# A change to a kernel

A Trainium2 kernel in raw Bass. Each change is traced through the code before it is run; then its result is given, and at the end why.

## The inputs

From the reference program:

~~~python
D_MODEL = 2048
BATCH = 1
SEQ = 256
DEPTH = 1
CHUNK = 64
D_MIX = D_MODEL
D_LRU = D_MIX // 2
N_LRU_HEADS = 8
LRU_HEAD_DIM = D_LRU // N_LRU_HEADS
D_SC = D_MIX - D_LRU
N_SC_GROUPS = 16
SC_GROUP_DIM = D_SC // N_SC_GROUPS
LRU_CONV_W = 4
SC_CONV_W = 3
RG_C = 8.0
D_FF = 5632
EPS = 1e-6
D_IN = 2 * D_LRU + 3 * D_SC
kernel_name = "hybrid_rglru_shortconv_macaron_block"
_drawn_inputs = setup_inputs
def setup_inputs(seed: int = 0) -> dict:
    key = jax.random.key(seed)
    ks = jax.random.split(key, 32)
    f32 = jnp.float32
    def nrm(k, shape, fan_in):
        return jax.random.normal(k, shape, f32) * (fan_in ** -0.5)
    def gain(k, shape):
        return 1.0 + 0.05 * jax.random.normal(k, shape, f32)
    L = DEPTH
    u = jax.random.uniform(ks[20], (L, D_LRU), f32, 0.9, 0.999)
    a0 = u ** (1.0 / RG_C)
    lam = jnp.log(a0) - jnp.log1p(-a0)
    return {
        "x": jax.random.normal(ks[0], (BATCH, SEQ, D_MODEL), f32),
        "ffn1_pre_g": gain(ks[1], (L, D_MODEL)),
        "ffn1_w_gate": nrm(ks[2], (L, D_MODEL, D_FF), D_MODEL),
        "ffn1_w_up": nrm(ks[3], (L, D_MODEL, D_FF), D_MODEL),
        "ffn1_w_down": nrm(ks[4], (L, D_FF, D_MODEL), D_FF),
        "ffn1_post_g": gain(ks[5], (L, D_MODEL)),
        "mix_pre_g": gain(ks[6], (L, D_MODEL)),
        "w_in": nrm(ks[7], (L, D_MODEL, D_IN), D_MODEL),
        "lru_conv_w": nrm(ks[8], (L, LRU_CONV_W, D_LRU), LRU_CONV_W),
        "lru_conv_b": 0.01 * jax.random.normal(ks[9], (L, D_LRU), f32),
        "lru_w_r": nrm(ks[10], (L, N_LRU_HEADS, LRU_HEAD_DIM, LRU_HEAD_DIM), LRU_HEAD_DIM),
        "lru_b_r": 0.01 * jax.random.normal(ks[11], (L, N_LRU_HEADS, LRU_HEAD_DIM), f32),
        "lru_w_i": nrm(ks[12], (L, N_LRU_HEADS, LRU_HEAD_DIM, LRU_HEAD_DIM), LRU_HEAD_DIM),
        "lru_b_i": 0.01 * jax.random.normal(ks[13], (L, N_LRU_HEADS, LRU_HEAD_DIM), f32),
        "lru_lambda": lam,
        "sc_conv_w": nrm(ks[14], (L, SC_CONV_W, D_SC), SC_CONV_W),
        "w_out": nrm(ks[15], (L, D_MIX, D_MODEL), D_MIX),
        "mix_post_g": gain(ks[16], (L, D_MODEL)),
        "ffn2_pre_g": gain(ks[17], (L, D_MODEL)),
        "ffn2_w_gate": nrm(ks[18], (L, D_MODEL, D_FF), D_MODEL),
        "ffn2_w_up": nrm(ks[19], (L, D_MODEL, D_FF), D_MODEL),
        "ffn2_w_down": nrm(ks[21], (L, D_FF, D_MODEL), D_FF),
        "ffn2_post_g": gain(ks[22], (L, D_MODEL)),
    }
def setup_inputs(seed=0):
    import zlib
    import numpy as np
    out = dict(_drawn_inputs(seed))
    spreads = {}
    factors = {'lru_conv_b': 3.309, 'lru_b_r': 64.0, 'lru_b_i': 52.549, 'ffn2_post_g': 3.577}
    for name, (base, spread) in spreads.items():
        noise = np.random.default_rng([zlib.crc32(name.encode()), seed]).standard_normal(out[name].shape)
        drawn = base * np.exp(spread * noise) if base else spread * noise
        out[name] = __import__('jax').numpy.asarray(drawn.astype(out[name].dtype))
    for name, factor in factors.items():
        out[name] = (out[name] * factor).astype(out[name].dtype)
    return out
~~~

## The kernel

This version passes the check below. Parts that the changes do not touch are left out, as marked.

~~~python
import concourse.bass as bass
from concourse import mybir
from contextlib import ExitStack
P = 128
TOK = 2
W = 512
GK = 2
SLOTS = 4
EPS = 1e-6
def hybrid_block_kernel(nc, x, f1_pre, f1_wg, f1_wu, f1_wd, f1_post, mix_pre, w_in, conv_w, conv_b,
                        w_r, b_r, w_i, b_i, lam, sc_w, w_out, mix_post, f2_pre, f2_wg, f2_wu, f2_wd,
                        f2_post, out):
# ... lines 13 to 15 left out
    D, F = f1_wg.shape[1], f1_wg.shape[2]
    DIN = w_in.shape[2]
    DL = lam.shape[1]
    HEADS = w_r.shape[1]
    TAPS_A, TAPS_B = conv_w.shape[1], sc_w.shape[1]
    T = TOK * P
    KD, KF = D // P, F // P
    MC = W // P
    NC = D // W
    FC = F // W
    JC = DL // W
    GP, GF = KD // GK, KF // GK
# ... lines 28 to 39 stand in the diff
    before, uses, last_use, count = [], [], [None] * SLOTS, [0] * SLOTS
    for g, s in enumerate(slots):
        before.append(last_use[s])
        count[s] += 1
        uses.append(count[s])
        last_use[s] = g
    class Place:
        def __init__(self, g0, it=0, stride=0):
            self.g0, self.it, self.stride = g0, it, stride
        def slot(self, j):
            return slots[self.g0 + j]
        def count(self, j):
            return self.it * self.stride + (self.g0 + j + 1)
# ... lines 53 to 60 left out
    PAIRS = (FC - 1) // 2
    HALVES = 2 * PAIRS
    UNITS = HALVES * GP
    SEVEN = (0, 2, 4, 6)
    NS = len(SEVEN)
    B21, B22, B11, B12 = range(4)
    U2, V4, V3 = range(3)
    M1, M6, M7, XB, M5, M4, M2, M3 = range(8)
# ... lines 69 to 76 left out
    FORMS = [slice(FORM[p, name], FORM_END, 6) for p, name in ((0, "D1"), (1, "D1"), (1, "D2"), (0, "S1"), (0, "S2"), (0, "S4"))]
    FORMS.insert(1, slice(FORM[0, "D2"], n_forms))
    NF = len(FORMS)
    ROUNDS = TOK + 2 * TOK * PAIRS
# ... lines 81 to 91 stand in the diff
    def rows(w):
        return w[0].rearrange("(k p) n -> p k n", p=P)
# ... lines 94 to 96 left out
    keep = nc.dram_tensor("resid_keep", [P, TOK, D], f32, kind="Internal").ap()
    ctx = ExitStack()
    with ctx:
        def sb(name, shape, dt=f32):
            return ctx.enter_context(nc.sbuf_tensor(name, shape, dt))
        def sem(name):
            return ctx.enter_context(nc.semaphore(name))
        ring_at = (nc.sbuf_base + 31) // 32 * 32
        raw = sb("raw", [P, SLOTS, GK, W])
# ... lines 106 to 110 left out
        gpost = sb("gpost", [P, D])
# ... lines 112 to 128 left out
        first = (nc.sbuf_base + 31) // 32 * 32
        region_at = first + (ring_at - first) % line
# ... lines 131 to 138 left out
        hT_all, o = at("hT_all", [P, 2, KF, T], 0, f32r)
        hT_hi, hT_lo, o = hT_all[:, 0], hT_all[:, 1], o // 2
        hT32, _ = at("hT32", [P, KF, T], o)
# ... lines 142 to 148 left out
        def over(name, shape, dt, place):
            return nc.alloc_sbuf_tensor_at(name, shape, dt, offset=place)
        ring = 4 * SLOTS * GK * W
        resid_at = ring_at + 3 * ring + 2 * 4 * KD * T
        u_raw = [over(f"u_raw{n}", [P, 2, 4, W], f32, a) for n, a in enumerate((ring_at, resid_at))]
        u_lo = [over(f"u_lo{n}", [P, 2, 4, W], f32r, a) for n, a in enumerate((ring_at, resid_at))]
        u_hi = [over(f"u_hi{n}", [P, 2, 4, W], f32r, a) for n, a in enumerate((ring_at + 2 * ring, ring_at + ring))]
# ... lines 156 to 178 stand in the diff
            return ring_of[p % 4 // 2][:, p % 2]
        def half(q):
# ... lines 181 to 183 left out
        o = 4 * KD * T
# ... lines 185 to 202 left out
        def bank(n, width=W, start=0):
            if isinstance(n, int):
                return ps[:, n * W + start:n * W + start + width]
            return ps[:, ds(n * W + start, width)]
        def columns(n, width=W):
            return slice(n * width, n * width + width) if isinstance(n, int) else ds(n * width, width)
        def part(t):
            return slice(t * P, t * P + P)
        raw_full = [sem(f"raw_full{s}") for s in range(SLOTS)]
        hi_ready = sem("hi_ready")
        lo_ready = sem("lo_ready")
        w_used = sem("w_used")
        tok0_done = sem("tok0_done")
# ... lines 216 to 218 left out
        heads_in, gpost_in = sem("heads_in"), sem("gpost_in")
# ... lines 220 to 224 left out
        fg_done = sem("fg_done")
# ... lines 226 to 238 left out
        hT_lo_done = sem("hT_lo_done")
# ... lines 240 to 260 left out
        unit_used = sem("unit_used")
# ... lines 262 to 265 left out
        evac = sem("evac")
        act_ready = sem("act_ready")
        pair_hid = sem("pair_hid")
        hT_out = sem("hT_out")
# ... lines 270 to 272 left out
        d_full = [sem(f"d_full{n}") for n in range(4)]
        d_hi_done, d_lo_done, d_used = sem("d_hi_done"), sem("d_lo_done"), sem("d_used")
        d_pair, d_sums = sem("d_pair"), sem("d_sums")
        dsum_hi_done, dsum_lo_done = sem("dsum_hi_done"), sem("dsum_lo_done")
        d_form, d_form_hi, d_form_lo = sem("d_form"), sem("d_form_hi"), sem("d_form_lo")
        n1_done, n1_out = sem("n1_done"), sem("n1_out")
        n6_done, n7_done = sem("n6_done"), sem("n7_done")
# ... lines 280 to 291 stand in the diff
            return lin(q, GP, UNITS * f + p + 1)
        def seven_count(f, q, n):
            return lin(q, NS, NS * HALVES * f + n + 1 - (f + 1))
        def sums_count(f, q, n):
            return lin(q, 2 * NS, 2 * (NS * HALVES * f + n + 1 - (f + 1)))
# ... lines 297 to 333 left out
        def _(sync):
            def load(pl, j, src):
                s = pl.slot(j)
# ... lines 337 to 344 stand in the diff
                    sync.dma_start(small_b[row:row + n, :], a).then_inc(small_b_in, 16)
                    row += n
# ... lines 347 to 352 left out
            def load_chunk(pl, w, c, js):
                for j in js:
                    load(pl, j, w[:, GK * j:GK * j + GK, columns(c)])
            def ffn(f):
                up, down = starts[f"up{f + 1}"], starts[f"down{f + 1}"]
                w_gate, w_up, w_down = ffn_w[f]
                for j in range(GP):
                    load_chunk(Place(up), w_gate, 0, [j])
                    for k in (X_LOADS[j] if f == 0 else ()):
                        t, c = BLOCKS[k]
                        sync.dma_start(resid[:, t, columns(c)], x_v[:, t, columns(c)]).then_inc(x_in[k], 16)
                if f == 0:
                    load_small_b()
                for j in range(GP):
                    load_chunk(Place(up + GP), w_up, 0, [j])
# ... lines 368 to 370 left out
                load_half(f, w_gate, (0, 0))
                with sync.Fori(0, PAIRS - 1) as it:
# ... lines 373 to 407 stand in the diff
                        sync.wait_ge(d_used, d_count(f, DS[-1]))
                        load_gain((f1_post, f2_post)[f], 2 * W)
            def load_half(f, w, q):
                it, c = q
                for p in range(GP):
                    if q[1] == 0 and p < 4:
                        old = Place(starts[f"up{f + 1}"])
                        if p < 2:
                            sync.wait_ge(lo_ready, old.count(2 * GP - 3 + 2 * p))
# ... lines 417 to 490 left out
                def form(name, p):
                    return xf32[:, FORM[p, name]:FORM_END:6, 1]
                def tile(p, k, t):
                    return x32[:, 2 * p + k:KD:4, part(t)]
                base = NF * f
                pool.tensor_tensor(form("D1", 0), tile(0, 1, 0), tile(0, 1, 1), ALU.subtract).then_inc(form_sum, 1)
                pool.tensor_tensor(xf32[:, FORM[0, "D2"], 1], x32[:, 0, part(0)], x32[:, 0, part(1)], ALU.subtract
                                   ).then_inc(form_sum, 1)
                pool.tensor_tensor(form("D1", 1), tile(1, 1, 0), tile(1, 1, 1), ALU.subtract).then_inc(form_sum, 1)
                pool.tensor_tensor(form("D2", 1), tile(1, 0, 0), tile(1, 0, 1), ALU.subtract).then_inc(form_sum, 1)
                pool.tensor_tensor(form("S1", 0), tile(0, 1, 1), tile(0, 0, 1), ALU.add).then_inc(form_sum, 1)
                pool.wait_ge(form_sum, base + 5)
                pool.tensor_tensor(form("S2", 0), form("S1", 0), tile(0, 1, 0), ALU.subtract).then_inc(form_sum, 1)
                pool.wait_ge(form_sum, base + 6)
                pool.tensor_tensor(form("S4", 0), tile(0, 0, 0), form("S2", 0), ALU.subtract).then_inc(form_sum, 1)
# ... lines 506 to 529 left out
        def _(act):
# ... lines 531 to 533 left out
            sc.activation(act_g[:, 0, 0:1], power[:, 0:1], ACT.Copy).then_inc(table_in, 1)
            act.wait_ge(table_in, 1)
            def split(pl, j):
                s = pl.slot(j)
                act.wait_ge(raw_full[s], pl.loaded(j))
                if not pl.first(j):
                    act.wait_ge(w_used, pl.freed(j))
                sc.copy(w_hi[:, s], raw[:, s]).then_inc(hi_ready, 1)
            def bank_square(n, t, out=act_g):
                sc.activation(out[:, t], bank(n * 2 + t), ACT.Square,
                              accum_out=sums[:, 0, t, (slice(n, n + 1) if isinstance(n, int) else ds(n, 1))]
# ... lines 545 to 553 stand in the diff
            def block_hi(r, k):
                t, c = BLOCKS[k]
                act.wait_ge(blk_xp, NBLK * r + k + 1)
                for m in range(MC):
                    f = MC * c + m
                    ins = sc.activation(xT_hi[:, f, part(t)], bank(2 * c + t, P, m * P), ACT.Copy,
                                        scale=cst[:, r * KD + f:r * KD + f + 1])
                ins.then_inc(blk_hi, 1)
# ... lines 562 to 676 left out
            def hidden_hi(f, b):
                r = ROUNDS * f + (TOK if b == 0 else TOK + 2 * TOK * ((b + 1) // 2))
                act.wait_ge(hT_out, r)
                tiles = slice(MC * b, MC * b + MC)
                sc.copy(hT_hi[:, tiles], hT32[:, tiles]).then_inc(hT_hi_done, 1)
            def summed_chunks(g0, n_groups, hook):
                with act.Fori(0, NC - 1) as it:
                    pl = Place(g0 + n_groups, it, n_groups)
                    for j in range(n_groups):
                        if j == hook:
                            act.wait_ge(w_used, pl.count(-1))
# ... lines 688 to 690 left out
            def ffn(f):
                up, down = starts[f"up{f + 1}"], starts[f"down{f + 1}"]
# ... lines 693 to 695 left out
                with act.Fori(0, PAIRS - 1) as it:
# ... lines 697 to 763 stand in the diff
                if q:
# ... lines 765 to 767 left out
                for t in range(TOK):
                    sc.activation(hid[:, t], bank(2 * (q % 2) + t), ACT.Copy, scale=rstd[:, 1, t:t + 1]
# ... lines 770 to 839 left out
        def _(dve):
# ... lines 841 to 846 left out
            def split(pl, j):
                s = pl.slot(j)
                dve.wait_ge(hi_ready, pl.count(j))
                ve.tensor_tensor(w_lo[:, s], raw[:, s], w_hi[:, s].bitcast(f32), ALU.subtract
                                 ).then_inc(lo_ready, 1)
            def gain_bank(d, n, t):
                dve.wait_ge(sq_done, n * TOK + (TOK * NC * d + t + 1))
                dve.wait_ge(gpost_in, 16 * ((1, 3, 4)[d] + (d != 1 and n >= 2)))
                out = kept(n)[:, t] if d != 1 and n < 2 else bank(n * 2 + t)
                ve.tensor_tensor(out, bank(n * 2 + t), gpost[:, columns(n)], ALU.mult).then_inc(fg_done, 1)
# ... lines 857 to 900 left out
            def pre_norm(r):
# ... lines 902 to 904 left out
                ve.tensor_scalar(mean[:, 1, :], tot[:, 1, :], 1 / D, EPS, ALU.mult, ALU.add).then_inc(mean_pre, 1)
            def hidden(f):
                dve.wait_ge(w_used, starts[f"up{f + 1}"] + 2 * GP)
# ... lines 908 to 911 left out
            def pair_hidden(f, q, t):
                dve.wait_ge(act_ready, lin(q, 1, TOK * PAIRS * f + t))
                dve.wait_ge(evac, lin(q, EVAC, EVAC * (HALVES * f + 1)))
                ve.scalar_tensor_tensor(out=half(q)[t][:], in0=half(q)[t][:], scalar=rstd[:, 1, t:t + 1],
# ... lines 916 to 921 stand in the diff
            def form_lo_of(f, *ns):
                for n in ns:
# ... lines 924 to 926 left out
                    ve.tensor_tensor(xf[:, FORMS[n], 1], xf32[:, FORMS[n], 1], xf[:, FORMS[n], 0].bitcast(f32),
                                     ALU.subtract).then_inc(form_lo, 1)
# ... lines 929 to 1026 left out
            def ffn(f):
                up, down = starts[f"up{f + 1}"], starts[f"down{f + 1}"]
# ... lines 1029 to 1033 left out
                if f == 0:
                    softplus("end")
                with dve.Fori(0, PAIRS - 1) as it:
                    half_steps(f, (it, 1))
                    half_steps(f, (it, 2))
# ... lines 1039 to 1081 stand in the diff
                    add_rest(f, t, 2)
                for t in range(TOK):
# ... lines 1084 to 1103 stand in the diff
                ve.tensor_tensor(xg[:, :, n, 1], xg32[:, :, n, 1], xg[:, :, n, 0].bitcast(f32), ALU.subtract
                                 ).then_inc(d_form_lo, 1)
            def down_lo(f, p):
                n = d_place(p)
                dve.wait_ge(d_hi_done, d_count(f, p))
                if p in DS:
                    dve.wait_ge(d_sums, 2 * ds_count(f, p))
                ve.tensor_tensor(d_lo[n][:], d_raw[n][:], d_hi[n][:].bitcast(f32), ALU.subtract).then_inc(d_lo_done, 1)
            def down_pair(f, p):
                b = d_raw[d_place(p)]
                dve.wait_ge(d_full[p % 4], d_loaded(f, p))
                ve.tensor_tensor(b[:, B12], b[:, B11], b[:, B12], ALU.add).then_inc(d_pair, 1)
# ... lines 1116 to 1125 stand in the diff
                                 ALU.subtract).then_inc(d_sums, 1)
# ... lines 1127 to 1153 stand in the diff
                    dve.wait_ge(small_xp, 2)
                    ve.tensor_copy(cst[:, KD:], bank(7, NB)).then_inc(cst_ready, 1)
# ... lines 1156 to 1283 left out
        def _(pe):
            te = nc.tensor
            def products(pl, j, hi, lo, kt, t, dst, start, stop):
                s = pl.slot(j)
                for k in range(GK):
                    xh, xl = hi[:, kt + k, part(t)], lo[:, kt + k, part(t)]
                    te.matmul(dst, xh, w_hi[:, s, k], start=start and k == 0, stop=False)
                    te.matmul(dst, xh, w_lo[:, s, k], start=False, stop=False)
                    last = te.matmul(dst, xl, w_hi[:, s, k], start=False, stop=stop and k == GK - 1)
                return last
            def group(pl, j, hi, lo, jk, n_groups, banks):
                pe.wait_ge(lo_ready, pl.count(j))
                for t in range(TOK):
                    last = products(pl, j, hi, lo, GK * jk, t, banks[t], jk == 0, jk == n_groups - 1)
                last.then_inc(w_used, 1)
# ... lines 1299 to 1370 left out
            def three(dst, xs, hi, lo, start, stop):
                te.matmul(dst, xs[0], hi, start=start, stop=False)
                te.matmul(dst, xs[0], lo, start=False, stop=False)
                return te.matmul(dst, xs[1], hi, start=False, stop=stop)
# ... lines 1375 to 1378 left out
                def form(name):
                    n = FORM[p, name]
                    return xf[:, n, 0], xf[:, n, 1]
                def raw_of(b):
                    return unit(u_hi, p)[:, b], unit(u_lo, p)[:, b]
                def plain(m, x1, b1, x2, b2):
                    three(bank(m), x1, *raw_of(b1), c == 0 and p == 0, False)
                    return three(bank(m), x2, *raw_of(b2), False, p == GP - 1)
# ... lines 1387 to 1408 left out
                def sum_of(b):
                    return t_hi[u][:, b], t_lo[:, u, b]
# ... lines 1411 to 1454 left out
            def ffn(f):
                up, down = starts[f"up{f + 1}"], starts[f"down{f + 1}"]
# ... lines 1457 to 1465 left out
                with pe.Fori(0, PAIRS - 1) as it:
                    half_steps(f, (it, 1))
# ... lines 1468 to 1537 stand in the diff
                        if r and t == 1 and j == SLOTS + 3:
# ... lines 1539 to 1545 stand in the diff
                    if t == 0:
                        last.then_inc(tok0_done, 1)
# ... lines 1548 to 1619 left out
~~~

## The check

Each version is built for the chip and then run in the instruction-level simulator with its race detector on. The run must end, and the outputs must be finite and agree with the reference within bounds. A version can fail by a data race, a semaphore race, a deadlock, NaN or inf, wrong values, a read of memory that it has not written, or a refusal by the build. The simulator fills memory that was never written with NaN and refuses most reads of bytes that still belong to an earlier tile.

## Change 1, to the kernel above

~~~diff
--- before.py
+++ after.py
@@ -28,12 +28,9 @@
     assert x.shape == (1, T, D) and DIN == 5 * DL and 2 * DL == D and JC == 2 and HEADS == DL // P
     assert GP == 2 * SLOTS and GF == 22 and NC == 4
     four = [j % SLOTS for j in range(GP)]
-    short = 2 * (SLOTS - 1)
-    odd = [j % (SLOTS - 1) for j in range(short)] + [j % SLOTS for j in range(GF - short)]
-    rest = [(j + 2) % SLOTS for j in range(GF)]
     slots, starts = [], {}
-    for name, n, pattern in (("up1", 2, four), ("down1", 1, odd + rest + four), ("in", 5 * JC, four),
-                             ("out", NC, four), ("up2", 2, four), ("down2", 1, odd + rest + four)):
+    for name, n, pattern in (("up1", 2, four), ("down1", 1, four), ("in", 5 * JC, four),
+                             ("out", NC, four), ("up2", 2, four), ("down2", 1, four)):
         starts[name] = len(slots)
         slots += pattern * n
     starts["end"] = len(slots)
@@ -81,11 +78,15 @@
     EVAC = 7
     assert FC == 2 * PAIRS + 1 and SEVEN == (0, 2, 4, 6) and NS % 2 == 0
     DU = GF - SLOTS
-    DS = tuple(range(2, DU, 2))
-    ND = len(DS)
+    NU = GF + DU
+    KK = list(range(GF)) + [GF - 2, GF - 1]
+    for k in range(SLOTS, GF - 2, 2):
+        KK += [k + 1, k]
+    DS = tuple(g for g, k in enumerate(KK) if k % 2 == 0 and (8 if g < GF else SLOTS) <= k < GF - 2)
+    ND, NF_D = len(DS), (GF - 2 - SLOTS) // 2
     N1, N5, N6, N7, N2, N4, N3, N8 = range(8)
     S1, S2, S4, D1 = range(4)
-    assert GF == 22 and NC == 4 and ND == 8 and DS[-1] == DU - 2
+    assert GF == 22 and NC == 4 and len(KK) == NU and NF_D == 8 and DS[-1] == NU - 1
     def lin(q, a, b):
         it, c = q
         return a * c + b if isinstance(it, int) else it * (2 * a) + (a * c + b)
@@ -156,23 +157,27 @@
         t_hi = [over("t_hi0", [P, 3, W], f32r, resid_at + 4 * TOK * D),
                 over("t_hi1", [P, 3, W], f32r, region_at + 4 * KF * T + 4 * (KF - 2 * MC) * T)]
         xT_at, gpost_at = ring_at + 3 * ring, resid_at + 4 * TOK * D
-        xg = over("xg", [P, ND, 4, 2, P], f32r, xT_at)
-        xg32 = over("xg32", [P, ND, 4, 2, P], f32, xT_at)
+        xg = over("xg", [P, NF_D, 4, 2, P], f32r, xT_at)
+        xg32 = over("xg32", [P, NF_D, 4, 2, P], f32, xT_at)
         unit_size = 4 * 4 * W
-        d_places = [(resid_at, ring_at + ring), (ring_at, ring_at + 2 * ring),
-                    (resid_at + unit_size, ring_at + ring + unit_size), (ring_at + unit_size, ring_at + 2 * ring + unit_size),
+        d_places = [(ring_at, ring_at + 2 * ring), (ring_at + unit_size, ring_at + 2 * ring + unit_size),
+                    (resid_at, ring_at + ring), (resid_at + unit_size, ring_at + ring + unit_size),
                     (region_at + unit_size, region_at + 2 * unit_size),
-                    (region_at + 4 * KF * T, region_at + 4 * KF * T + unit_size)]
+                    (region_at + 4 * KF * T + unit_size, region_at + 4 * KF * T + 2 * unit_size)]
         d_raw = [over(f"d_raw{n}", [P, 4, W], f32, a) for n, (a, _) in enumerate(d_places)]
         d_lo = [over(f"d_lo{n}", [P, 4, W], f32r, a) for n, (a, _) in enumerate(d_places)]
         d_hi = [over(f"d_hi{n}", [P, 4, W], f32r, a) for n, (_, a) in enumerate(d_places)]
-        form_tmp = over("form_tmp", [P, 2, ND, P], f32, resid_at + unit_size)
-        rest_of = over("rest_of", [P, TOK, 2, W], f32, region_at)
+        rest_of = [over("rest_a", [P, TOK, 2, W], f32, gpost_at + 4 * 2 * W),
+                   over("rest_b", [P, TOK, 2, W], f32, region_at + 3 * unit_size)]
         dsum = over("dsum", [P, 3, W], f32, gpost_at)
         dsum_lo = over("dsum_lo", [P, 3, W], f32r, gpost_at)
         dsum_hi = over("dsum_hi", [P, 3, W], f32r, gpost_at + 4 * 3 * W)
         def d_place(p):
-            return p % 4 if p < DU - 2 else p - (DU - 6)
+            return p % 4 if p < NU - 2 else p - (NU - 6)
+        def d_bank(g, n):
+            return bank(n if g >= GF else (n + 4) % 8)
+        def ds_before(g):
+            return DS[DS.index(g) - 1]
         def kept(c):
             return (hid, hid_x)[c]
         def unit(ring_of, p):
@@ -280,12 +285,13 @@
         rest_ready = sem("rest_ready")
         rest_added = sem("rest_added")
         kept_out = sem("kept_out")
+        pair_done = sem("pair_done")
         def seven(q, p):
             return p in SEVEN and (q[1] > 0 or p > 0)
         def d_loaded(f, p):
-            return 16 * (f * len(range(p % 4, DU, 4)) + p // 4 + 1)
+            return 16 * (f * len(range(p % 4, NU, 4)) + p // 4 + 1)
         def d_count(f, p):
-            return DU * f + p + 1
+            return NU * f + p + 1
         def ds_count(f, p):
             return ND * f + DS.index(p) + 1
         def unit_count(f, q, p):
@@ -337,8 +343,8 @@
                 if not pl.first(j):
                     sync.wait_ge(lo_ready, pl.freed(j))
                 sync.dma_start(raw[:, s], src).then_inc(raw_full[s], 16)
-            def load_gain(g, first=0):
-                sync.dma_start(gpost[:, first:], g[:, first:].broadcast_to([P, D - first])).then_inc(gpost_in, 16)
+            def load_gain(g, first=0, end=D):
+                sync.dma_start(gpost[:, first:end], g[:, first:end].broadcast_to([P, end - first])).then_inc(gpost_in, 16)
             def load_small_b():
                 row = 0
                 for a, n in ((mix_pre[0].rearrange("(k p) -> k p", p=P), KD), (f2_pre[0].rearrange("(k p) -> k p", p=P), KD)):
@@ -373,35 +379,25 @@
                     load_half(f, w_up, (it, 1))
                     load_half(f, w_gate, (it, 2))
                 load_half(f, w_up, (0, HALVES - 1))
-                for j in range(GF):
-                    if j == 0:
-                        sync.wait_ge(unit_used, unit_count(f, (0, HALVES - 1), 4))
-                    if j == 2:
-                        sync.wait_ge(unit_used, unit_count(f, (0, HALVES - 1), 5))
-                    load_chunk(Place(down), w_down, 0, [j])
-                    if j == 5:
-                        sync.wait_ge(unit_used, unit_count(f, (0, HALVES - 1), 7))
-                        load_gain((f1_post, f2_post)[f])
-                pl = Place(down + GF)
-                load_chunk(pl, w_down, 1, range(GF))
-                for p in range(DU):
-                    if p % 2 and p < 4:
-                        sync.wait_ge(lo_ready, pl.count(GF - 4 + p))
-                    elif p == 2:
-                        sync.wait_ge(d_form, 8 * (f + 1))
-                    elif p >= 4:
-                        sync.wait_ge(d_used, d_count(f, p - 4))
-                    sync.dma_start(d_raw[d_place(p)].rearrange("p (k n) c -> p k (n c)", k=GK),
-                                   w_down[:, GK * p:GK * p + GK, 2 * W:4 * W]).then_inc(d_full[p % 4], 16)
-                last = Place(down + 2 * GF)
+                for g in range(NU):
+                    if g < 4:
+                        sync.wait_ge(unit_used, unit_count(f, (0, HALVES - 1), 4 + g))
+                    else:
+                        sync.wait_ge(d_used, d_count(f, g - 4))
+                    if g == DS[ND - NF_D - 1] + 4:
+                        load_gain((f1_post, f2_post)[f], 0, 2 * W)
+                    first = 2 * W * (g // GF)
+                    sync.dma_start(d_raw[d_place(g)].rearrange("p (k n) c -> p k (n c)", k=GK),
+                                   w_down[:, GK * KK[g]:GK * KK[g] + GK, first:first + 2 * W]).then_inc(d_full[g % 4], 16)
+                pl = Place(down)
                 for j in range(2 * SLOTS):
-                    if j == 2:
-                        sync.wait_ge(d_used, d_count(f, DU - 3))
                     if j < SLOTS:
-                        sync.dma_start(raw[:, last.slot(j)], w_down[:, GK * (DU + j):GK * (DU + j) + GK, columns(2)]
-                                       ).then_inc(raw_full[last.slot(j)], 16)
+                        if j % 2 == 0:
+                            sync.wait_ge(d_used, d_count(f, NU - 4 + j // 2))
+                        sync.dma_start(raw[:, pl.slot(j)], w_down[:, GK * j:GK * j + GK, columns(2)]
+                                       ).then_inc(raw_full[pl.slot(j)], 16)
                     else:
-                        load(last, j, w_down[:, GK * (DU + j - SLOTS):GK * (DU + j - SLOTS) + GK, columns(3)])
+                        load(pl, j, w_down[:, GK * (j - SLOTS):GK * (j - SLOTS) + GK, columns(3)])
                     if j == SLOTS - 1:
                         for t in range(TOK):
                             sync.dma_start(resid[:, t], keep[:, t] if f else x_v[:, t]).then_inc(resid_back, 16)
@@ -545,9 +541,9 @@
                               ).then_inc(sq_done, 1)
             def last_square(d, t):
                 if d != 1:
-                    act.wait_ge(rest_added, 2 * TOK * (d // 2) + TOK + t + 1)
+                    act.wait_ge(rest_added, TOK * NC * (d // 2) + 3 * TOK + t + 1)
                 elif t == 0:
-                    act.wait_ge(tok0_done, 2 + NC)
+                    act.wait_ge(tok0_done, 1 + NC)
                 else:
                     act.wait_ge(w_used, starts["up2"])
                 bank_square(NC - 1, t)
@@ -697,67 +693,75 @@
                     half_steps(f, (it, 1))
                     half_steps(f, (it, 2))
                 half_steps(f, (0, HALVES - 1), True)
-                for j in range(GF):
-                    if j == 0:
-                        act.wait_ge(unit_used, unit_count(f, (0, HALVES - 1), 6))
-                    if j == 2:
-                        act.wait_ge(unit_used, unit_count(f, (0, HALVES - 1), 7))
-                    if j == GP:
-                        for n in range(2 * TOK):
-                            pair_copy(f, (0, HALVES), n, M5 + n)
-                    split(Place(down), j)
-                    if j % 2 == 0 and j // 2 + 2 < FC:
-                        hidden_hi(f, j // 2 + 2)
-                for j in range(GF):
-                    if j == GP:
-                        act.wait_ge(w_used, Place(down).count(GF - 1))
-                        for t in range(TOK):
-                            bank_square(0, t, kept(0))
-                    split(Place(down + GF), j)
-                    if j in (6, 9, 12, 15):
-                        form_hi_of_down(f, j // 3 - 2)
                 down_hi(f, 0)
                 down_hi(f, 1)
-                act.wait_ge(w_used, Place(down + GF).count(GF - 1))
-                for t in range(TOK):
-                    bank_square(1, t, kept(1))
+                act.wait_ge(unit_used, unit_count(f, (0, HALVES - 1), 6))
+                hidden_hi(f, 2)
                 down_hi(f, 2)
-                for p in DS:
-                    down_hi(f, p + 1)
-                    down_sums_hi(f, p)
-                    if p < DS[-1]:
-                        down_hi(f, p + 2)
-                last = Place(down + 2 * GF)
+                act.wait_ge(unit_used, unit_count(f, (0, HALVES - 1), 7))
+                hidden_hi(f, 3)
+                down_hi(f, 3)
+                for n in range(2 * TOK):
+                    pair_copy(f, (0, HALVES), n, M5 + n)
+                down_hi(f, 4)
+                for n in range(4):
+                    form_hi_of_down(f, n)
+                for p in range(5, DS[0]):
+                    hidden_hi(f, p - 1)
+                    down_hi(f, p)
+                for b in range(DS[0] - 1, FC):
+                    hidden_hi(f, b)
+                down_hi(f, DS[0])
+                for g in DS[:ND - NF_D]:
+                    down_hi(f, g + 1)
+                    down_sums_hi(f, g)
+                    down_hi(f, g + 2)
+                first_sum_out(f, 0)
+                down_hi(f, GF - 1)
+                down_hi(f, GF)
+                down_hi(f, GF + 1)
+                for c in range(2):
+                    for t in range(TOK):
+                        act.wait_ge(rest_added, TOK * NC * f + TOK * c + t + 1)
+                        bank_square(c, t, kept(c))
+                down_hi(f, GF + 2)
+                down_hi(f, GF + 3)
+                for g in DS[ND - NF_D:]:
+                    if g < NU - 1:
+                        down_hi(f, g + 1)
+                    down_sums_hi(f, g)
+                    if g < NU - 1:
+                        down_hi(f, g + 2)
+                last = Place(down)
                 for j in range(SLOTS):
                     split(last, j)
-                act.wait_ge(n1_done, f + 1)
-                sc.copy(rest_of[:, 0, 0], bank(N1)).then_inc(n1_out, 1)
+                first_sum_out(f, 1)
                 for j in range(SLOTS, 2 * SLOTS):
                     split(last, j)
-                act.wait_ge(rest_ready, 4 * (f + 1))
+                act.wait_ge(rest_ready, 8 * (f + 1))
                 for c in range(2):
                     act.wait_ge(fg_done, TOK * NC * 2 * f + TOK * (c + 1))
                     for t in range(TOK):
                         sc.copy(bank(2 * c + t), kept(c)[:, t]).then_inc(kept_out, 1)
                 for t in range(TOK):
-                    act.wait_ge(rest_added, 2 * TOK * f + t + 1)
+                    act.wait_ge(rest_added, TOK * NC * f + 2 * TOK + t + 1)
                     bank_square(2, t)
+            def first_sum_out(f, pair):
+                act.wait_ge(n1_done, 2 * f + pair + 1)
+                sc.copy(rest_of[pair][:, 0, 0], d_bank(GF * pair, N1)).then_inc(n1_out, 1)
             def form_hi_of_down(f, n):
-                act.wait_ge(d_form, 8 * f + 2 * n + 2)
+                act.wait_ge(d_form, 4 * f + n + 1)
                 sc.copy(xg[:, :, n, 0], xg32[:, :, n, 1]).then_inc(d_form_hi, 1)
             def down_hi(f, p):
                 n = d_place(p)
                 act.wait_ge(d_full[p % 4], d_loaded(f, p))
-                if p < 4:
-                    old = Place(starts[f"down{f + 1}"] + GF)
-                    act.wait_ge(w_used, old.count(GF - 3 + p // 2 * 2))
                 if p in DS:
                     act.wait_ge(d_pair, ds_count(f, p))
                 sc.copy(d_hi[n][:], d_raw[n][:]).then_inc(d_hi_done, 1)
             def down_sums_hi(f, p):
                 act.wait_ge(d_sums, 2 * ds_count(f, p))
                 if p > DS[0]:
-                    act.wait_ge(d_used, d_count(f, p - 2))
+                    act.wait_ge(d_used, d_count(f, ds_before(p)))
                 sc.copy(dsum_hi[:], dsum[:]).then_inc(dsum_hi_done, 1)
             def z_scale(q):
                 act.wait_ge(w_used, starts["in"] + GP * (q + 1))
@@ -916,6 +920,8 @@
                                         in1=half((0, 0))[t][:], op0=ALU.mult, op1=ALU.mult).then_inc(pair_hid, 1)
             def hidden_lo(f, b):
                 dve.wait_ge(hT_hi_done, FC * f + b + 1)
+                if b >= 2:
+                    dve.wait_ge(d_form, 4 * (f + 1))
                 tiles = slice(MC * b, MC * b + MC)
                 ve.tensor_tensor(hT_lo[:, tiles], hT32[:, tiles], hT_hi[:, tiles].bitcast(f32), ALU.subtract
                                  ).then_inc(hT_lo_done, 1)
@@ -1039,43 +1045,61 @@
                 last = (0, HALVES - 1)
                 half_steps(f, last)
                 hidden_lo(f, 0)
+                down_lo(f, 0)
+                bank_sums(f, last, range(2))
                 hidden_lo(f, 1)
-                for j in range(GF):
-                    if j == 0:
-                        bank_sums(f, last, range(2))
-                    if j == 1:
-                        bank_sums(f, last, range(2, EVAC))
-                    if j == 2:
-                        pair_hidden(f, last, 0)
-                        pair_hidden(f, last, 1)
-                    split(Place(down), j)
-                    if j % 2 == 0 and j // 2 + 2 < FC:
-                        hidden_lo(f, j // 2 + 2)
-                for j in range(GF):
-                    if j == GP + 2:
-                        for t in range(TOK):
-                            gain_bank(2 * f, 0, t)
-                    split(Place(down + GF), j)
-                    if j in (2, 3, 5, 6, 8, 9, 11, 12):
-                        down_form(f, (2, 3, 5, 6, 8, 9, 11, 12).index(j))
-                    elif j in (7, 13, 16, 18):
-                        down_form_lo(f, (7, 13, 16, 18).index(j))
-                down_lo(f, 0)
                 down_lo(f, 1)
-                for t in range(TOK):
-                    gain_bank(2 * f, 1, t)
+                bank_sums(f, last, range(2, EVAC))
+                pair_hidden(f, last, 0)
+                pair_hidden(f, last, 1)
+                down_lo(f, 2)
+                down_lo(f, 3)
+                for n in range(4):
+                    down_form(f, n)
+                down_lo(f, 4)
+                hidden_lo(f, 2)
+                down_form_lo(f, 0)
+                down_form_lo(f, 1)
+                down_lo(f, 5)
+                hidden_lo(f, 3)
+                down_form_lo(f, 2)
+                down_form_lo(f, 3)
+                down_lo(f, 6)
+                hidden_lo(f, 4)
+                down_lo(f, 7)
                 down_pair(f, DS[0])
-                for p in DS:
-                    down_sums(f, p)
-                    down_lo(f, p)
-                    down_sums_lo(f, p)
-                    down_lo(f, p + 1)
-                    if p < DS[-1]:
-                        down_pair(f, p + 2)
-                last = Place(down + 2 * GF)
+                for g in DS[:ND - NF_D]:
+                    down_sums(f, g)
+                    down_lo(f, g)
+                    down_sums_lo(f, g)
+                    down_lo(f, g + 1)
+                    hidden_lo(f, g // 2 + 1)
+                    if g + 2 in DS:
+                        down_pair(f, g + 2)
+                down_lo(f, GF - 2)
+                down_rest(f, 0)
+                down_lo(f, GF - 1)
+                down_lo(f, GF)
+                for c in range(2):
+                    for t in range(TOK):
+                        add_rest(f, t, c)
+                down_lo(f, GF + 1)
+                for c in range(2):
+                    for t in range(TOK):
+                        gain_bank(2 * f, c, t)
+                down_lo(f, GF + 2)
+                down_pair(f, GF + 3)
+                for g in DS[ND - NF_D:]:
+                    down_sums(f, g)
+                    down_lo(f, g)
+                    down_sums_lo(f, g)
+                    if g < NU - 1:
+                        down_lo(f, g + 1)
+                        down_pair(f, g + 2)
+                last = Place(down)
                 for j in range(SLOTS):
                     split(last, j)
-                down_rest(f)
+                down_rest(f, 1)
                 for j in range(SLOTS, 2 * SLOTS):
                     split(last, j)
                 for t in range(TOK):
@@ -1084,20 +1108,22 @@
                     gain_bank(2 * f, 2, t)
             def down_form(f, n):
                 def tile(k, t):
-                    first = GK * DS[0] + k
-                    return hT_all[:, :, first:first + 2 * GK * (ND - 1) + 1:2 * GK, part(t)].bitcast(f32)
-                if n:
-                    dve.wait_ge(d_form, 8 * f + n)
-                if n % 2:
-                    ins = ve.tensor_tensor(xg32[:, :, n // 2, 1], form_tmp[:, 0], form_tmp[:, 1], ALU.add)
-                elif n // 2 == S1:
-                    ins = ve.tensor_tensor(form_tmp[:], tile(1, 1), tile(0, 1), ALU.add)
-                elif n // 2 == S2:
-                    ins = ve.tensor_tensor(form_tmp[:], form_tmp[:], tile(1, 0), ALU.subtract)
-                elif n // 2 == S4:
-                    ins = ve.tensor_tensor(form_tmp[:], tile(0, 0), form_tmp[:], ALU.subtract)
+                    first = GK * SLOTS + k
+                    return hT32[:, first:first + 2 * GK * (NF_D - 1) + 1:2 * GK, part(t)]
+                def form(m):
+                    return xg32[:, :, m, 1]
+                if n == S1:
+                    dve.wait_ge(hT_out, ROUNDS * (f + 1))
+                elif n != D1:
+                    dve.wait_ge(d_form, 4 * f + n)
+                if n == S1:
+                    ins = ve.tensor_tensor(form(S1), tile(1, 1), tile(0, 1), ALU.add)
+                elif n == S2:
+                    ins = ve.tensor_tensor(form(S2), form(S1), tile(1, 0), ALU.subtract)
+                elif n == S4:
+                    ins = ve.tensor_tensor(form(S4), tile(0, 0), form(S2), ALU.subtract)
                 else:
-                    ins = ve.tensor_tensor(form_tmp[:], tile(1, 0), tile(1, 1), ALU.subtract)
+                    ins = ve.tensor_tensor(form(D1), tile(1, 0), tile(1, 1), ALU.subtract)
                 ins.then_inc(d_form, 1)
             def down_form_lo(f, n):
                 dve.wait_ge(d_form_hi, 4 * f + n + 1)
@@ -1116,10 +1142,10 @@
             def down_sums(f, p):
                 b = d_raw[d_place(p)]
                 dve.wait_ge(d_pair, ds_count(f, p))
-                if p > DS[0]:
-                    dve.wait_ge(d_used, d_count(f, p - 2))
-                else:
+                if p == GF + 3:
                     dve.wait_ge(fg_done, TOK * NC * 2 * f + 2 * TOK)
+                elif p > DS[0]:
+                    dve.wait_ge(d_used, d_count(f, ds_before(p)))
                 ve.tensor_tensor(dsum[:, U2], b[:, B12], b[:, B22], ALU.subtract).then_inc(d_sums, 1)
                 dve.wait_ge(d_sums, 2 * ds_count(f, p) - 1)
                 ve.tensor_tensor(dsum[:, V4:V3 + 1], b[:, B21:B11 + 1:2], dsum[:, U2:U2 + 1].broadcast_to([P, 2, W]),
@@ -1127,27 +1153,36 @@
             def down_sums_lo(f, p):
                 dve.wait_ge(dsum_hi_done, ds_count(f, p))
                 ve.tensor_tensor(dsum_lo[:], dsum[:], dsum_hi[:].bitcast(f32), ALU.subtract).then_inc(dsum_lo_done, 1)
-            def down_rest(f):
-                n11, n12, n21, n22 = (rest_of[:, t, n] for t in range(TOK) for n in range(2))
-                dve.wait_ge(n1_out, f + 1)
-                dve.wait_ge(n6_done, f + 1)
-                ve.tensor_tensor(n12, bank(N6), n11, ALU.add).then_inc(rest_ready, 1)
-                dve.wait_ge(n7_done, f + 1)
-                dve.wait_ge(rest_ready, 4 * f + 1)
-                ve.tensor_tensor(n21, n12, bank(N7), ALU.subtract).then_inc(rest_ready, 1)
-                ve.tensor_tensor(n12, bank(N5), n12, ALU.subtract).then_inc(rest_ready, 1)
-                dve.wait_ge(rest_ready, 4 * f + 2)
-                ve.tensor_tensor(n22, bank(N5), n21, ALU.subtract).then_inc(rest_ready, 1)
+            def down_rest(f, pair):
+                def total(n):
+                    return d_bank(GF * pair, n)
+                done = 8 * f + 4 * pair
+                n11, n12, n21, n22 = (rest_of[pair][:, t, n] for t in range(TOK) for n in range(2))
+                dve.wait_ge(n1_out, 2 * f + pair + 1)
+                dve.wait_ge(n6_done, 2 * f + pair + 1)
+                ve.tensor_tensor(n12, total(N6), n11, ALU.add).then_inc(rest_ready, 1)
+                dve.wait_ge(n7_done, 2 * f + pair + 1)
+                dve.wait_ge(rest_ready, done + 1)
+                ve.tensor_tensor(n21, n12, total(N7), ALU.subtract).then_inc(rest_ready, 1)
+                ve.tensor_tensor(n12, total(N5), n12, ALU.subtract).then_inc(rest_ready, 1)
+                dve.wait_ge(rest_ready, done + 2)
+                ve.tensor_tensor(n22, total(N5), n21, ALU.subtract).then_inc(rest_ready, 1)
             def add_rest(f, t, c):
-                pl = Place(starts[f"down{f + 1}"] + 2 * GF)
-                dve.wait_ge(rest_ready, 4 * (f + 1))
-                if c == 2:
+                pl = Place(starts[f"down{f + 1}"])
+                dve.wait_ge(rest_ready, 8 * f + 4 * (c // 2 + 1))
+                if c < 2:
+                    if c + t < 2:
+                        dve.wait_ge(pair_done, 3 * f + 2 * c + t + 1)
+                    else:
+                        dve.wait_ge(d_used, d_count(f, GF - 1))
+                elif c == 2:
                     dve.wait_ge(w_used, pl.count(SLOTS - 1))
                 elif t == 0:
-                    dve.wait_ge(tok0_done, (2 + NC) * f + 2)
+                    dve.wait_ge(tok0_done, (1 + NC) * f + 1)
                 else:
                     dve.wait_ge(w_used, pl.count(2 * SLOTS - 1))
-                ve.tensor_tensor(bank(2 * c + t), bank(2 * c + t), rest_of[:, t, c - 2], ALU.add).then_inc(rest_added, 1)
+                ve.tensor_tensor(bank(2 * c + t), bank(2 * c + t), rest_of[c // 2][:, t, c % 2], ALU.add
+                                 ).then_inc(rest_added, 1)
             def softplus(what):
                 s, q, neg, w, w2 = (soft[:, n] for n in range(5))
                 if what == "lambda":
@@ -1468,70 +1503,70 @@
                     half_steps(f, (it, 2))
                 last = (0, HALVES - 1)
                 half_steps(f, last)
-                def hidden_in(j):
-                    if j % 2 == 0:
-                        pe.wait_ge(hT_lo_done, FC * f + j // 2 + 1)
                 pe.wait_ge(m1_out, HALVES * (f + 1))
-                pe.wait_ge(evac, EVAC * (HALVES * (f + 1) - 1) + 1)
-                pl = Place(down)
-                for j in range(GF - 4):
-                    hidden_in(j)
-                    group(pl, j, hT_hi, hT_lo, j, GF, (bank(0), bank(1)))
-                    if j == 3:
+                pe.wait_ge(evac, EVAC * (HALVES * (f + 1) - 1) + 2)
+                pe.wait_ge(hT_out, ROUNDS * (f + 1) - 2 * TOK)
+                for g in range(GF):
+                    if g % 2 == 0:
+                        pe.wait_ge(hT_lo_done, FC * f + g // 2 + 1)
+                    down_unit(f, g)
+                    if g == 1:
                         for n in range(2 * TOK):
                             pair_transpose(f, (0, HALVES), n, M5 + n)
-                last_groups(pl, GF - 4, hT_hi, hT_lo, GF, (bank(0), bank(1)), hidden_in)
-                pl = Place(down + GF)
-                for j in range(GF):
-                    group(pl, j, hT_hi, hT_lo, j, GF, (bank(2), bank(3)))
-                for p in range(DU):
-                    down_unit(f, p)
-                down_last(f, Place(down + 2 * GF), None if f else 1)
-            def down_unit(f, p):
-                a12, a22, a11, a21 = ((hT_hi[:, GK * p + k, part(t)], hT_lo[:, GK * p + k, part(t)])
+                pe.wait_ge(rest_ready, 8 * f + 4)
+                for g in range(GF, NU):
+                    down_unit(f, g)
+                down_last(f, Place(down), None if f else 1)
+            def down_unit(f, g):
+                k0, first, last_of_pair = GK * KK[g], g in (0, GF), g == GF - 1
+                a12, a22, a11, a21 = ((hT_hi[:, k0 + k, part(t)], hT_lo[:, k0 + k, part(t)])
                                       for k in range(GK) for t in range(TOK))
-                b21, b22, b11, b12 = ((d_hi[d_place(p)][:, b], d_lo[d_place(p)][:, b]) for b in (B21, B22, B11, B12))
-                end = p == DS[-1]
+                b21, b22, b11, b12 = ((d_hi[d_place(g)][:, b], d_lo[d_place(g)][:, b]) for b in (B21, B22, B11, B12))
                 def plain(n, x1, b1, x2, b2):
-                    three(bank(n), x1, *b1, p == 0, False)
-                    return three(bank(n), x2, *b2, False, False)
-                pe.wait_ge(d_lo_done, d_count(f, p))
-                if p not in DS:
-                    plain(N8, a21, b12, a22, b22)
+                    three(d_bank(g, n), x1, *b1, first, False)
+                    last = three(d_bank(g, n), x2, *b2, False, last_of_pair)
+                    if last_of_pair:
+                        last.then_inc(pair_done, 1)
+                    return last
+                pe.wait_ge(d_lo_done, d_count(f, g))
+                if g not in DS:
                     plain(N2, a11, b11, a12, b21)
+                    plain(N4, a21, b11, a22, b21)
                     plain(N3, a11, b12, a12, b22)
-                    plain(N4, a21, b11, a22, b21).then_inc(d_used, 1)
+                    three(d_bank(g, N8), a21, *b12, first, False)
+                    last = three(d_bank(g, N8), a22, *b22, False, last_of_pair)
+                    last.then_inc(d_used, 1)
                     return
-                first = p == DS[0]
+                first, end = g in (DS[0], GF + 3), g in (DS[ND - NF_D - 1], DS[-1])
                 def form(n):
-                    return xg[:, DS.index(p), n, 0], xg[:, DS.index(p), n, 1]
+                    m = (KK[g] - SLOTS) // 2
+                    return xg[:, m, n, 0], xg[:, m, n, 1]
                 def sum_of(b):
                     return dsum_hi[:, b], dsum_lo[:, b]
-                if first:
-                    pe.wait_ge(fg_done, TOK * NC * 2 * f + TOK)
-                last = three(bank(N1), a11, *b11, first, end)
+                if g == DS[0]:
+                    pe.wait_ge(hT_out, ROUNDS * (f + 1))
+                    pe.wait_ge(d_form_lo, 4 * (f + 1))
+                elif first:
+                    pe.wait_ge(fg_done, TOK * NC * 2 * f + 2 * TOK)
+                last = three(d_bank(g, N1), a11, *b11, first, end)
                 if end:
                     last.then_inc(n1_done, 1)
-                three(bank(N2), a12, *b21, False, False)
-                if first:
-                    pe.wait_ge(d_form_lo, 4 * (f + 1))
-                three(bank(N3), form(S4), *b22, False, False)
-                three(bank(N5), form(S1), *b12, first, end)
-                if first:
-                    pe.wait_ge(fg_done, TOK * NC * 2 * f + 2 * TOK)
-                pe.wait_ge(dsum_lo_done, ds_count(f, p))
-                last = three(bank(N6), form(S2), *sum_of(U2), first, end)
+                three(d_bank(g, N2), a12, *b21, False, False)
+                three(d_bank(g, N3), form(S4), *b22, False, False)
+                three(d_bank(g, N5), form(S1), *b12, first, end)
+                pe.wait_ge(dsum_lo_done, ds_count(f, g))
+                last = three(d_bank(g, N6), form(S2), *sum_of(U2), first, end)
                 if end:
                     last.then_inc(n6_done, 1)
-                last = three(bank(N7), form(D1), *sum_of(V3), first, end)
+                last = three(d_bank(g, N7), form(D1), *sum_of(V3), first, end)
                 if end:
                     last.then_inc(n7_done, 1)
-                three(bank(N4), a22, *sum_of(V4), False, False).then_inc(d_used, 1)
+                three(d_bank(g, N4), a22, *sum_of(V4), False, False).then_inc(d_used, 1)
             def down_last(f, pl, r):
                 for j in range(SLOTS):
                     pe.wait_ge(lo_ready, pl.count(j))
                     for t in range(TOK):
-                        last = products(pl, j, hT_hi, hT_lo, GK * (DU + j), t, bank((N2, N4)[t]), False, j == SLOTS - 1)
+                        last = products(pl, j, hT_hi, hT_lo, GK * j, t, bank((N2, N4)[t]), False, j == SLOTS - 1)
                     last.then_inc(w_used, 1)
                 for t in range(TOK):
                     for j in range(SLOTS, 2 * SLOTS):
@@ -1539,7 +1574,7 @@
                             block_transpose(r, 0)
                         if t == 0:
                             pe.wait_ge(lo_ready, pl.count(j))
-                        last = products(pl, j, hT_hi, hT_lo, GK * (DU + j - SLOTS), t, bank((N3, N8)[t]), False,
+                        last = products(pl, j, hT_hi, hT_lo, GK * (j - SLOTS), t, bank((N3, N8)[t]), False,
                                         j == 2 * SLOTS - 1)
                         if t == TOK - 1:
                             last.then_inc(w_used, 1)
~~~

### Trace

1. Hunks in order.
- Slots: down patterns shrink to `four`.
- Constants: `KK`, `NU`, a new `DS`, `NF_D`.
- Overlays: places of `d_raw`/`d_lo`/`d_hi` are permuted and the last one moves by `unit_size`, `form_tmp` goes, and `rest_of` becomes two buffers. `d_bank` swaps bank halves for the first pair.
- Semaphores: `pair_done` is new, and `d_loaded`/`d_count` use `NU`.
- sync: `load_gain` gains an end column, one loop of `NU` units replaces the chunk loads, and the last loads use chunks 0 to 3.
- ACT: `last_square` counts change, the down sequence is rewritten, and `first_sum_out` is added.
- DVE: `hidden_lo` waits on forms, the down sequence is rewritten, and `down_form`, `down_sums`, `down_rest` and `add_rest` change.
- PE: `down_unit` serves both column pairs, and `down_last` reads tiles 0 to 7.

2. Constants. `KK` is 0..21, then 20, 21, then 5,4,7,6,...,19,18. That gives 22+2+16 = 40 = `NU` (22+18). `DS` takes g = 8,10,12,14,16,18 from the first pass and 25,27,...,39 from the second, so `ND` = 14, `NF_D` = 8 and `DS[-1]` = 39. The assert holds. `DS[ND - NF_D - 1]` is 18 and `DS[6]` is 25 = `GF + 3`.

3. Do the places of units 38 and 39 destroy live hidden tiles? With KF = 44 and T = 256 a tile is 1024 bytes, and `unit_size` is 8192. Place 4 covers tiles 8 to 23 of `hT_hi`; place 5 covers the same tiles of `hT_lo`. Their k values are 4 to 11, last read at g = 24 to 31. Loads 38 and 39 wait for `d_used` of 34 and 35. `down_last` reads tiles 0 to 7 only. No overlap in time.

4. Is `rest_b` safe? It covers tiles 24 to 31, k = 12 to 15, last read at g = 32 to 35. Its first write is `first_sum_out(f, 1)`, behind the `n1_done` raised at g = 39. PE runs matmuls in program order, so those reads are over.

5. PSUM. In the first pass `d_bank` gives N2, N4, N3, N8 = banks 0,1,2,3 and N1, N5, N6, N7 = 4,5,6,7. The `pair_transpose` work in banks 4 to 7 happens at g = 1; the first write to those banks by a unit is at g = 8, behind `hT_out` at `ROUNDS * (f + 1)`. At g = 21 the groups of N2, N4 and N3 each raise `pair_done`, matching `3 * f + 2 * c + t + 1` for banks 0, 1, 2; bank 3 waits on `d_used` of 21. The counts agree.

6. Progress. At g = 8 ACT's `down_hi` needs `d_pair` 1, which DVE raises once load 8 lands, after `d_used` of 4. PE unit 4 needs `hT_lo_done` 3 and `d_lo_done` 5. DVE's `hidden_lo(f, 2)` follows four forms that need all pair rounds; PE issues its transposes after g = 1, which needs `hidden_lo` 0 and `down_lo` 1. Then `hidden_lo` runs b = 5..10 at g = 8..18 with `hidden_hi` already issued for all b. No cycle appears.

7. `gpost` in the down phase. It shares bytes with `dsum`: `dsum` and `dsum_lo` are `gpost_at`+0..6144, `dsum_hi` is +6144..12288. The gain load of 2*W columns covers +0..4096 and follows the wait `d_used` of 18, issued at g = 22. That wait covers every first-pass reader of `dsum`.

8. `rest_a` is placed at `gpost_at + 4 * 2 * W`, that is +4096..12288. So `rest_of[0][:, 0, 0]` is +4096..6144. With `U2, V4, V3 = range(3)`, `dsum_lo[:, V3]` is also +4096..6144. Who still reads those bytes when rest_a is first written?
 The writer is ACT:
 `act.wait_ge(n1_done, 2 * f + pair + 1)` then `sc.copy(rest_of[pair][:, 0, 0], d_bank(GF * pair, N1)).then_inc(n1_out, 1)`.
 For f = 0, pair = 0 the wait is for 1.
 PE at g = 18 issues `last = three(d_bank(g, N1), a11, *b11, first, end)` and raises `n1_done` there. Only after that come N2, N3, N5, then `pe.wait_ge(dsum_lo_done, ds_count(f, g))` with count 6, then N6 with `sum_of(U2)`, then `three(d_bank(g, N7), form(D1), *sum_of(V3), first, end)`. The N7 matmuls read `dsum_lo[:, V3]` later than the increment that releases ACT.

9. Can an earlier ACT wait close this? Before the copy, ACT runs `down_hi(f, 19)`, `down_sums_hi(f, 18)` and `down_hi(f, 20)`. Load 19 needs `d_used` of 15, load 20 needs `d_used` of 16, and `down_sums_hi` waits `d_sums` 12 and `d_used` of `ds_before(18)` = 16. None reaches the end of unit 18, nor `n7_done`. The V3 read and the ACT write are unordered.

10. DVE is exposed too. `down_sums_lo(f, 18)` reads `dsum` and writes `dsum_lo` after `dsum_hi_done` 6. The ACT copy does not wait for `dsum_lo_done`, and N1 on PE precedes PE's wait on it, since N1 needs `d_lo_done` of 18 but not `dsum_lo_done`. DVE issues `down_lo(f, 18)` before `down_sums_lo(f, 18)`, so the copy may even meet that subtraction. The Trainium skill's overview page says that engines are independent processors ordered only through semaphores; none orders these.

11. Is the rest of `rest_a` covered? `down_rest(f, 0)` on DVE waits `n1_out`, `n6_done`, then `n7_done` before n21. But n12 (+6144..8192, over `dsum_hi[:, U2]`) is written after `n6_done`. The last reader of U2 is N6, so those bytes are free. n21 is +8192..10240, over `dsum_hi[:, V4]`, written after `n7_done`; PE then still issues `three(d_bank(g, N4), a22, *sum_of(V4), False, False)`, which reads it. This is a second unordered pair. n22 falls on `dsum_hi[:, V3]`, whose N7 read is finished.

12. Second pass: `down_sums` at g = 25 waits `fg_done`, which follows the `add_rest` reads of `rest_a`, so reuse there is ordered. `rest_b` does not touch `dsum`.

13. Weighing. Deadlock and build refusal found no support. The ACT copy of the N1 total into `rest_a` overlaps bytes that PE's N7 matmuls and DVE's subtraction still use, with only `n1_done` between; it is missing on every schedule and comes first, ahead of the n21 versus N4 pair. Wrong values could follow, but the race detector should report the unordered access before the outputs are compared. The forecast is a data race in SBUF around unit 18 of the first feed-forward.

Verdict before the run: it fails with a data race (chance of passing: 4 in 100).

### Result

The version read memory that it had not written, or went out of bounds.

~~~text
RuntimeError: Attempt to read data for sbuf tensor dsum_lo_88 (id: 68) accessed memory that's potentially conflicting with
  - rest_a_85 (line 151, 
~~~

## Trying a fix

Step 8 found it: `dsum_lo_88` (id 68) is the tensor read, and `rest_a_85` (its entry, line 151, is cut) holds the bytes. `first_sum_out(f, 0)` must wait for unit 18's `d_used`, raised by its last matmul, N4; this also closes step 11's pair through `n1_out`.

~~~diff
--- before.py
+++ after.py
@@ -717,4 +717,5 @@
                     down_sums_hi(f, g)
                     down_hi(f, g + 2)
+                act.wait_ge(d_used, d_count(f, DS[ND - NF_D - 1]))
                 first_sum_out(f, 0)
                 down_hi(f, GF - 1)
~~~

Unit 18 raises `d_used` after N6, N7 and N4 have read their sums, so the copy and, behind `n1_out`, all of `down_rest(f, 0)` follow those reads. No cycle shows: unit 18 needs only ACT work issued before this wait, and DVE reaches `down_sums_lo(f, 18)` without `n1_out`. The count is 19 for f = 0 and 59 for f = 1. The remaining risk is an overlay or count in the second pass, which the first run may never have reached. Chance of passing: 77 in 100.

The patched version passed the check.

The run confirms the wait, checked in the simulator only, not on a chip. The message bears out only the first pair; that the wait also orders the second is read from the code. "must wait for unit 18's `d_used`" is too strong: the copy's bytes are free once N7 is done, at `n7_done`; only n21 needs N4. The copy gives up its overlap with N4, and its `n1_done` wait is now redundant for the first pair.

## Why change 1 failed

A buffer laid over an operand that other engines still use may be written only once their last use of the shared bytes is ordered before the write, by a wait on that use or on something ordered after it; the Trainium skill's overview page says engines run in parallel and are ordered only by semaphores. Before the change `rest_of` stood at `region_at`, off the `dsum` bytes, so the early `n1_done` was harmless there. Without that order a chip could multiply by overwritten values (not run).

The trace in hindsight. Steps 8 and 9 found the real pair and the missing order. Step 13 chose the wrong kind of failure: "the race detector should report the unordered access before the outputs are compared". It weighed a race report against wrong values and did not ask whether the simulator would first refuse the read as bytes now held by another tensor. The stated check includes that refusal, and the diff shows `rest_a` and `dsum_lo` as separate `over(...)` tensors on the same bytes, with the write able to land before the read. That made an ownership refusal a possible first report; printed code alone does not fix which check speaks first.

The second pair of step 11, n21 over `dsum_hi[:, V4]` against the N4 matmuls, is real in the failing version. The byte offsets and unit numbers in steps 3, 4, 7 and 9 recount correctly.

To carry over. When a result buffer is moved onto bytes of an operand that other engines still use, check that the writer's wait is raised by the last use of those bytes or by something ordered after it. If the two are separately named overlays and the write can come first, expect that this simulator may refuse the stale read rather than name a race.
